# A change to a kernel

A Trainium2 kernel in raw Bass. Each change is traced through the code before it is run; then its result is given, and at the end why.

## The inputs

From the reference program:

~~~python
D_MODEL = 1024
BATCH = 1
SEQ = 256
DEPTH = 2
CHUNK = 64
N_MEM = 256
NORM_EPS = 1e-6
NEG_BIG = -1e30
GATE_CLIP = 60.0
MIX_WIDTH = D_MODEL
POOL_WIDTH = MIX_WIDTH // 2
POOL_WINDOWS = (2, 4, 8, 16)
POOL_GROUPS = len(POOL_WINDOWS)
POOL_GROUP_DIM = POOL_WIDTH // POOL_GROUPS
REC_WIDTH = MIX_WIDTH - POOL_WIDTH
REC_EXPAND = 128
REC_HEADS = REC_WIDTH // REC_EXPAND
REC_HEAD_DIM = REC_WIDTH // REC_HEADS
ATT_HEADS = 16
ATT_HEAD_DIM = MIX_WIDTH // ATT_HEADS
BAND_CHUNKS = 8
BAND = (BAND_CHUNKS + 1) * CHUNK
REL_CLIP = 256
MEM_HEADS = 4
MEM_HEAD_DIM = D_MODEL // MEM_HEADS
FF_DIM = 4 * D_MODEL
N_EVEN = (DEPTH + 1) // 2
N_ODD = DEPTH // 2
N_A_LAYERS = DEPTH // 2
N_B_LAYERS = DEPTH - N_A_LAYERS
HEAD_DIM = 64
SB_HEADS = D_MODEL // HEAD_DIM
SWA_Q_HEADS = D_MODEL // HEAD_DIM
SWA_KV_HEADS = 4
SWA_GROUP = SWA_Q_HEADS // SWA_KV_HEADS
WINDOW = 128
Q_BLOCK = 128
D_FF = 2816
ROPE_THETA = 10000.0
RMS_EPS = 1e-6
FFN_RES_SCALE = 0.5
def setup_inputs(seed=0):
    out = dict(first_inputs(seed))
    for name, value in second_inputs(seed + 1).items():
        if name != "x":
            out[name + "_2"] = value
    return out
def setup_inputs(seed=0):
    import zlib
    import numpy as np
    out = dict(_drawn_inputs(seed))
    spreads = {}
    factors = {'rec_out_gain': 2.774,
     'rel_bias': 4.163,
     'ffn1_norm_2': 8.0,
     'mix_norm_2': 8.0,
     'ffn2_norm_2': 8.0,
     'kv_norm_2': 8.0,
     'swa_sinks_2': 200.0,
     'final_norm_2': 23.749}
    for name, (base, spread) in spreads.items():
        noise = np.random.default_rng([zlib.crc32(name.encode()), seed]).standard_normal(out[name].shape)
        drawn = base * np.exp(spread * noise) if base else spread * noise
        out[name] = __import__('jax').numpy.asarray(drawn.astype(out[name].dtype))
    for name, factor in factors.items():
        out[name] = (out[name] * factor).astype(out[name].dtype)
    return out
~~~

## The kernel

This version passes the check below. Parts that the changes do not touch are left out, as marked.

~~~python
from contextlib import ExitStack
import numpy as np
import concourse.bass as bass
from concourse import mybir
P = 128
S = 256
TB = S // P
D = 1024
KT = D // P
CH = 256
RAW = 3
RING = 3
# ... lines 13 to 16 left out
REL = 256
# ... lines 18 to 24 left out
PAIRS = 8
HALVED = 2
PARTS = ("v0", "v1", "q0", "k0", "q1", "k1", "q2", "k2", "q3", "k3", "v2", "v3")
SCORES_BEHIND = {4: 0, 5: 1, 6: 2, 7: 3, 8: 4, 9: 5, 10: 6, 11: 7}
# ... lines 29 to 37 stand in the diff
    t = {}
    t["ident"] = np.eye(P)
    t["after"] = (i[:, None] > i[None, :])
    t["upto"] = (i[:, None] <= i[None, :])
    span, pair = [], []
    for m in LEVELS:
# ... lines 44 to 49 left out
        same = (i[:, None] // (2 * m)) == (i[None, :] // (2 * m))
# ... lines 51 to 88 left out
def build(nc, a, out):
# ... lines 90 to 96 left out
    ctx = ExitStack()
    def sb(name, shape, dt=f32):
        return ctx.enter_context(nc.sbuf_tensor(name, shape, dt))
    def sem(name):
        return ctx.enter_context(nc.semaphore(name))
    with ctx:
        raw = sb("raw", [P, RAW, 2048])
        w_hi = sb("w_hi", [P, RING, 2048], f32r)
        w_lo = sb("w_lo", [P, RING, 2048], f32r)
        x = sb("x", [P, TB, D])
        xn = sb("xn", [P, TB, D])
        at_hl = sb("at_hl", [P, KT, 2, S], f32r)
        mem_hl = sb("mem_hl", [P, KT, 2, S], f32r)
        at_h, at_l, mem_h, mem_l = (t[:, :, i, :] for t in (at_hl, mem_hl) for i in range(2))
# ... lines 111 to 113 left out
        ident = sb("ident", [P, P])
# ... lines 115 to 120 left out
        Y = ctx.enter_context(nc.psum_tensor("Y", [P, 4, 512], f32))
        C = ctx.enter_context(nc.psum_tensor("C", [P, 4, 512], f32))
        used = [0]
        def room(cols, start=None):
# ... lines 125 to 128 left out
        def tiles(ap, n):
            return ap.rearrange("p (a b) -> p a b", a=n)
# ... lines 131 to 147 left out
        flat = "p a b -> p (a b)"
# ... lines 149 to 158 left out
        SEEN = 3 * P
        front = room(2 * SEEN + 4 * S)
# ... lines 161 to 164 left out
        pr = [pr_all[:, i * 2 * S:(i + 1) * 2 * S] for i in range(3)]
        pT = [pT_all[:, i * 2 * S:(i + 1) * 2 * S] for i in range(3)]
# ... lines 167 to 173 left out
        rot = [room(2 * S) for _ in range(2)]
# ... lines 175 to 183 left out
        relu = [front[:, i * 2 * S:(i + 1) * 2 * S] for i in range(3)]
        full = pr
        total = pT
        loaded = [sem(f"loaded{i}") for i in range(RAW)]
        hi_split = sem("hi_split")
# ... lines 189 to 194 stand in the diff
        guessed = sem("guessed")
        x_ready = sem("x_ready")
        xn_ready = sem("xn_ready")
        xt_ready = sem("xt_ready")
        at_hi = sem("at_hi")
        at_lo = sem("at_lo")
# ... lines 201 to 206 left out
        hid_hi = sem("hid_hi")
# ... lines 208 to 238 left out
        probs_copied = sem("probs_copied")
# ... lines 240 to 242 left out
        turned, rotated = sem("turned"), sem("rotated")
# ... lines 244 to 259 left out
        def wide_col(name, l, c):
            part, first = c % 2 * 512, c // 2 * 512
# ... lines 262 to 267 left out
        even_cols = [("w_in_ab", 0, c, "T" if c in (2, 3) else "N" if c in (8, 9) else "W", "at")
# ... lines 269 to 287 left out
        qkv_to = [wide(vt, int(part[1])) if part[0] == "v" else halves(qT if part[0] == "q" else kT, int(part[1])) for part in PARTS]
        kv_to = [wide(vt, 0), halves(kT, 0)]
        q_to = [halves(qT, c) for c in range(4)]
# ... lines 291 to 317 left out
        def counts(s):
            if s[0] == "norm":
                return dict(norm=1, rms=s[1] != "same", xn=2, turned=4 * (s[1] != "out"))
# ... lines 321 to 331 stand in the diff
                return dict(chunk=4, y=1)
            if s[0] == "relu_ff":
                return dict(chunk=2 * N_REL, y=1, copied=N_REL, hid=N_REL, hid_hi=N_REL, front=1, summed=N_REL - 1)
            if s[0] == "swiglu":
                return dict(chunk=3 * N_GLU, y=1, copied=N_GLU, up=N_GLU - 1, hid=N_GLU, front=1, summed=N_GLU - 1)
# ... lines 337 to 353 stand in the diff
            if s[0] in ("post", "meanwhile"):
                gain_done.append((x_ready, at.x + TB))
            if s[0] in ("norm", "even_cols", "meanwhile"):
# ... lines 357 to 363 stand in the diff
        def stick_bank(h):
            return C[:, h % 4, :]
        def halves_of(pair):
            return C[:, 2 * pair:2 * pair + 2, :].rearrange("p i (a n) -> p i n a", a=2)
        front_bank = C[:, 0, :]
        f_h, f_l = (t[:, 0:4, :] for t in (at_h, at_l))
        hid_pairs = [t.rearrange("p a (b c) -> p (a b) c", c=S) for t in (hid_h, hid_l)]
        def att_pair(k, i):
# ... lines 372 to 388 stand in the diff
            def load(src, slot, at, first=False):
                if not first:
                    sp.wait_ge(lo_split, at - RAW + 1)
                sp.dma_start(raw[:, slot, :].rearrange("p (k n) -> p k n", k=src.shape[1]), src) \
                    .then_inc(loaded[slot], 16)
            def load_halves(src, n):
                to = raw[:, n, :].rearrange("p (k n) -> p k n", k=KT)
                sp.dma_start(to[:, 0:4, :], src[:, 0:4, :]).then_inc(half_in[n], 16)
                sp.dma_start(to[:, 4:8, :], src[:, 4:8, :]).then_inc(loaded[n], 16)
# ... lines 398 to 400 left out
            for s, at in before:
                n = at.chunk
                if s[0] in ("mem_att", "even_cols", "kv_cols", "meanwhile"):
                    for i, spec in enumerate(s[1]):
# ... lines 405 to 408 left out
                        if s[0] == "even_cols" and i == RAW:
                            sp.dma_start(mem_x, a["mem"][0].rearrange("(b p) d -> p b d", p=P)).then_inc(mem_in, 16)
# ... lines 411 to 423 left out
                elif s[0] == "relu_ff":
                    l, end = s[1], n + 2 * N_REL - 1
                    load(col("w_ff1", l, 0), n % RAW, n)
                    with nc.sync.Fori(0, (N_REL - 1) // 3) as t:
                        for j in range(3):
                            up, down = n + 1 + 2 * j, n + 2 + 2 * j
# ... lines 430 to 443 left out
                elif s == ("norm", "out"):
                    for b in range(TB):
                        for i in range(2):
                            sp.wait_ge(xn_ready, 2 * (at.xn + b) + i + 1)
                            part = slice(i * 512, (i + 1) * 512)
# ... lines 449 to 451 left out
        def _(pool):
# ... lines 453 to 457 left out
            def scale(k, share_no):
# ... lines 459 to 464 left out
            for s, at in before:
# ... lines 466 to 492 left out
                elif s[0] == "att" and s[1] == "band":
# ... lines 494 to 497 left out
                    def load_bias(p):
# ... lines 499 to 502 left out
                        for q, keys in ((0, S), (64, 192)):
                            src = bass.AP(table.tensor, first + q, [[1, 64], [2 * REL + 1, 2], [1, keys]])
# ... lines 505 to 519 left out
        def _(act):
# ... lines 521 to 611 left out
            def copied(i, specs, to, at):
                if specs[i][3] == "W":
                    if to[i] is not None:
                        first = (i - 1) % 4
                        act.wait_ge(chunk_done, at.chunk + i + 1)
# ... lines 617 to 637 stand in the diff
                n = len(specs)
                for i in range(n):
                    hi(at.chunk + i + AHEAD)
                    if n > 2 and i == n - 1:
                        norm_hi("at", then, Y)
                    copied(i, specs, to, at)
                    if i == 0:
                        norm_guess("at", then)
                if n == 2:
                    norm_hi("at", then, Y)
            def kv_cols_(to, at):
                for i in range(2):
# ... lines 650 to 652 left out
                    act.wait_ge(chunk_done, at.chunk + i + 1)
                    nc.scalar.activation(to[i], tiles(Y[:, 3 * i, :], 2), ACT.Copy).then_inc(cols_copied, 1)
# ... lines 655 to 657 left out
            def front_out(at):
                act.wait_ge(front_turned, at.front + 1)
                return nc.scalar.activation(hid_h[:, 0, :], Y[:, 2, :], ACT.Copy)
            def relu_ff(at):
                n = at.chunk
                def units(j, t=None):
                    step = (lambda v: v) if t is None else (lambda v: t * 3 + v)
                    act.wait_ge(up_summed, step(at.summed + j))
                    nc.scalar.activation(relu[j % 3], total[j % 3], ACT.Relu).then_inc(cols_copied, 1)
                    act.wait_ge(cols_copied, step(at.copied + j + 1))
# ... lines 668 to 711 left out
            def contexts(i, at, kind):
                if kind == "stick":
                    act.wait_ge(weights_used, 2 * i + 2)
                else:
                    act.wait_ge(probs_used, at.head + (i + 1 if kind == "mem" else 2 * i + 2))
                if kind == "mem":
                    nc.scalar.activation(at_h[:, 2 * i:2 * i + 2, :], tiles(ctx_bank(kind, i), 2), ACT.Copy).then_inc(ctx_hi, 1)
                elif kind == "band":
                    nc.scalar.activation(tiles(att_pair(0, i), 2), backwards(att_bank(i)), ACT.Copy).then_inc(ctx_hi, 1)
                else:
                    nc.scalar.activation(att_pair(0, i), att_bank(i), ACT.Copy).then_inc(ctx_hi, 1)
            def mem_att(specs, to, at):
                n, h0 = at.chunk, at.head
                def mem_exps(i):
# ... lines 726 to 728 left out
                    for b in range(TB):
                        j = 2 * i + b
                        last = nc.scalar.activation(pr[i % 3][:, b * S:(b + 1) * S], mem_bank(i)[:, b * S:(b + 1) * S], ACT.Exp,
                                                    bias=a_stat[:, 0, j:j + 1], scale=0.0625, accum_out=a_stat[:, 1, j:j + 1])
                    last.then_inc(probs_ready, 1)
                def mem_out(k):
# ... lines 735 to 741 stand in the diff
                copied(1, specs, to, at)
                hi(n + 4)
                mem_exps(0)
                copied(2, specs, to, at)
# ... lines 746 to 823 left out
            def att(kind, at):
# ... lines 825 to 839 left out
                            exps("band", SCORES_BEHIND[j - 1], at)
# ... lines 841 to 945 left out
        def _(dve):
# ... lines 947 to 958 left out
            def lo_part(n, i):
                dve.wait_ge(hi_split, n + 1)
                cols = slice(i * 1024, (i + 1) * 1024)
# ... lines 962 to 975 left out
            def rms(b, at, shift):
                j = 2 * at.rms + b
                guess, v4, part, r = (stat[:, k, j:j + 1] for k in (2, 3, 4, 6))
# ... lines 979 to 990 left out
            def norm_scale(to, at, blocks=range(TB), shift=0, parts=1):
                for b in blocks:
                    src = mem_x[:, b, :] if to == "mem" else x[:, b, :]
                    if to != "same":
                        rms(b, at, shift)
                    for i in range(parts):
                        cols = slice(i * D // parts, (i + 1) * D // parts)
                        scaled(src, b, at, to == "same", cols).then_inc(xn_ready, 2 // parts)
            def norm_lo(to, at, banks, blocks=range(TB), some=range(2)):
                h, l = (mem_h, mem_l) if to == "mem" else (at_h, at_l)
                for b in blocks:
                    for k in some:
                        dve.wait_ge(at_hi, at.turned + 2 * b + k + 1)
                        part = (slice(None), slice(4 * k, 4 * k + 4), slice(b * P, (b + 1) * P))
# ... lines 1005 to 1024 left out
            def post_add(b):
                V.tensor_tensor(x[:, b, :], x[:, b, :], xn[:, b, :], ALU.add).then_inc(x_ready, 1)
# ... lines 1027 to 1032 left out
            def post_ahead(at, then, banks):
# ... lines 1034 to 1041 left out
                lo_part(then.chunk - 1 + AHEAD, 1).then_inc(lo_split, 1)
                norm_lo("at", then, banks, [1])
            def add_ahead(factor, at, then):
                add(factor, at, [0])
                norm_scale("at", then, [0], 0, 2)
                add(factor, at, [1])
                norm_lo("at", then, C, [0])
# ... lines 1049 to 1061 stand in the diff
                        norm_lo("at", then, Y)
            def add(factor, at, blocks=range(TB)):
                for b in blocks:
                    if b == 0:
                        dve.wait_ge(y_ready, at.y)
                    else:
                        dve.wait_ge(chunk_done, at.chunk)
                    V.scalar_tensor_tensor(x[:, b, :], Y[:, 2 * b:2 * b + 2, :].rearrange(flat), factor, x[:, b, :],
                                           ALU.mult, ALU.add).then_inc(x_ready, 1)
# ... lines 1071 to 1076 stand in the diff
            def relu_ff(at):
                n = at.chunk
                def units(j, t=None):
                    dve.wait_ge(chunk_done, n + 2 * j if t is None else t * 6 + (n + 2 * j))
                    V.reduce_sum(tiles(total[j % 3], 2), halves_of(j % 2), X).then_inc(up_summed, 1)
                    dve.wait_ge(hid_hi, at.hid_hi + j + 1 if t is None else t * 3 + (at.hid_hi + j + 1))
# ... lines 1083 to 1098 left out
            def swiglu(at):
                n = at.chunk
                def units(j, t=None):
                    step = (lambda k, v: v) if t is None else (lambda k, v: t * k + v)
                    dve.wait_ge(chunk_done, step(6, n + 3 * j + 1))
                    V.reduce_sum(tiles(total[1], 2), halves_of(1), X).then_inc(up_summed, 1)
                    dve.wait_ge(cols_copied, step(2, at.copied + j + 1))
                    dve.wait_ge(up_summed, step(2, at.summed + j))
                    up = total[1]
# ... lines 1108 to 1138 left out
            def contexts(i, at, kind):
                dve.wait_ge(ctx_hi, at.ctx + i + 1)
                if kind == "mem":
                    V.tensor_tensor(at_l[:, 2 * i:2 * i + 2, :], tiles(ctx_bank(kind, i), 2),
                                    at_h[:, 2 * i:2 * i + 2, :].bitcast(f32), ALU.subtract).then_inc(ctx_lo, 1)
# ... lines 1144 to 1148 left out
            def mem_att(at):
                n, h0 = at.chunk, at.head
                def mem_max(i):
# ... lines 1152 to 1157 left out
                    V.tensor_scalar(a_stat[:, 0, two], a_stat[:, 4, two], -0.0625, None, ALU.mult).then_inc(scores_max, 1)
                def mem_shares(k):
                    two = slice(2 * k, 2 * k + 2)
                    dve.wait_ge(probs_ready, h0 + k + 1)
                    again(V.reciprocal(a_stat[:, 2, two], a_stat[:, 1, two]))
                    for b in range(TB):
                        p = pr[k % 3][:, b * S:(b + 1) * S]
# ... lines 1165 to 1177 stand in the diff
                mem_shares(3)
                for i in range(4):
                    contexts(i, at, "mem")
            def maxima(kind, p, at, bank):
                h0 = at.head
# ... lines 1183 to 1186 left out
                for h in (2 * p, 2 * p + 1):
# ... lines 1188 to 1190 left out
                    for b, (first, end) in enumerate(SEEN_BLOCKS):
                        if kind == "band":
                            added, size = bias[p % 2][:, h % 2 * S + (1 - b) * P:h % 2 * S + S], 1.0
                        else:
                            added, size = mask[:, first:end], 0.125
# ... lines 1196 to 1200 left out
                if kind == "swa":
# ... lines 1202 to 1204 left out
                    V.tensor_tensor(tiles(a_stat[:, 3, four], 2), m, sink[0], ALU.add).then_inc(scores_max, 2)
                else:
                    V.tensor_scalar(a_stat[:, 0, four], a_stat[:, 4, four], -1.0, None, ALU.mult).then_inc(scores_max, 2)
# ... lines 1208 to 1270 left out
            def keeps(p):
                for h in (2 * p, 2 * p + 1):
                    dve.wait_ge(soft_ready, h + 1)
                    V.scalar_tensor_tensor(pair_pr[p % 3][:, h % 2, :], stick_bank(h)[:, 0:SEEN], 0.0, band_sc[h % 4],
                                           ALU.max, ALU.add).then_inc(keep_ready, 1)
# ... lines 1276 to 1280 left out
                    V.tensor_tensor(keep_l[p % 2][:, h % 2, :], pair_pr[p % 3][:, h % 2, :], keep_h[p % 2][:, h % 2, :].bitcast(f32),
                                    ALU.subtract).then_inc(keep_lo, 1)
            def att(kind, at):
                if kind == "band":
# ... lines 1285 to 1290 stand in the diff
                        if kind == "band":
                            maxima("band", p, at, lambda h: C[:, h % 2, :])
                        else:
                            fold(p)
                    if kind == "band" and j - 1 in TURNS_BEHIND:
# ... lines 1296 to 1305 left out
            def rope_(t, c, done, bank=None):
                turned_to = Y[:, c if bank is None else bank, :]
                cos, sin = (rope[:, i:i + 1, :].broadcast_to([P, 2, S]) for i in range(2))
                dve.wait_ge(turned, done + c + 1)
# ... lines 1310 to 1313 left out
                V.tensor_tensor(halves(t, c), tiles(rot[0], 2), tiles(rot[1], 2), ALU.add).then_inc(rotated, 1)
            def rope_keys(at):
                dve.wait_ge(swa_in, 16 * 7)
                V.tensor_scalar(sinks[:, 16:32], sinks[:, 0:16], -1.0, None, ALU.mult).then_inc(sink_ready, 1)
# ... lines 1318 to 1367 left out
            def even(at):
# ... lines 1369 to 1405 left out
                for b in range(TB):
                    r = h_stat[:, 6, 4 * b:4 * b + 4][:, :, None].broadcast_to([P, 4, P])
                    again(V.tensor_tensor(tiles(xn[:, b, 0:512], 4), tiles(C[:, 2 + b, :], 4), r, ALU.mult))
                    V.tensor_tensor(xn[:, b, 0:512], xn[:, b, 0:512], g_t[:, b, :], ALU.mult).then_inc(rec_normed, 1)
                for b in range(TB):
                    dve.wait_ge(rec_hi, b + 1)
                    part = (slice(None), slice(4, 8), slice(b * P, (b + 1) * P))
                    V.tensor_tensor(at_l[part], tiles(C[:, b, :], 4), at_h[part].bitcast(f32), ALU.subtract).then_inc(rec_lo, 1)
                    if b == 0:
                        lo(at.chunk + 1 + AHEAD)
            for i, (s, at) in enumerate(before):
# ... lines 1417 to 1424 left out
                elif s[0] in ("post", "add") and net[i + 1] == ("norm", "ahead"):
                    continue
                elif s[0] == "norm":
                    norm(s[1], at)
                elif s[0] == "post":
                    post(at)
# ... lines 1431 to 1437 stand in the diff
                    kv_cols_(at)
                elif s[0] == "even_cols":
                    even_cols_(len(s[1]), at)
# ... lines 1441 to 1453 left out
        def _(pe):
            mm = nc.tensor.matmul
            def split_ready(n, t=None):
                pe.wait_ge(lo_split, n + 1 if t is None else t * 6 + (n + 1))
            def front_part(n, h, l, b, to, split, passes=(0, 2, 1)):
                wh, wl = (w[:, n % RING, :].rearrange("p (k c) -> p k c", k=KT) for w in (w_hi, w_lo))
                part = slice(b * P, (b + 1) * P)
                for j in passes:
# ... lines 1462 to 1465 left out
                    for k in range(KT):
                        if j != 1 and k % 4 == 0:
                            pe.wait_ge(at_hi if j == 0 else at_lo, split + 2 * b + k // 4 + 1)
# ... lines 1469 to 1486 left out
            def pair_chunk(n, hl, pair, t=None, some=range(2)):
                wh, wl = (w[:, n % RING, :].rearrange("p (k c) -> p k c", k=KT) for w in (w_hi, w_lo))
# ... lines 1489 to 1513 left out
            def col_chunk(n, kind, h, l, bank, t=None, split=None, some=range(2)):
                split_ready(n, t)
                if split is not None:
                    pe.wait_ge(at_lo, split + 1)
                wh, wl = (w[:, n % RING, :].rearrange("p (k c) -> p k c", k=KT) for w in (w_hi, w_lo))
                for i in some:
                    part = slice(i * P, (i + 1) * P)
                    to = bank[:, i * S:(i + 1) * S]
                    if kind == "T":
                        passes = [((wh[:, k, part], h[:, k, :]), (wh[:, k, part], l[:, k, :]), (wl[:, k, part], h[:, k, :]))
                                  for k in range(KT)]
                    else:
                        passes = [((h[:, k, part], wh[:, k, :]), (h[:, k, part], wl[:, k, :]), (l[:, k, part], wh[:, k, :]))
                                  for k in range(KT)]
                    order = [(k, j) for k in range(KT) for j in range(3)]
                    if split is not None:
                        order = [(k, j) for j in ((0, 2, 1) if kind == "T" else (0, 1, 2)) for k in range(KT)]
                    for step, (k, j) in enumerate(order):
                        if split is not None and step % 4 == 0 and (kind == "N" or i == 0) and step // KT != 1:
                            pe.wait_ge(at_hi if step < KT else at_lo, split + (2 * i if kind == "N" else 2) + k // 4 + 1)
# ... lines 1534 to 1539 stand in the diff
                for b in range(TB):
                    for k in range(4):
                        tokens = (slice(None), 4 * part + k, slice(b * P, (b + 1) * P))
                        for still, moving, j in ((h, wh, 0), (h, wl, 1), (l, wh, 2)):
                            last = mm(banks[:, b, :], still[tokens], moving[:, k, :],
                                      start=part == 0 and k == 0 and j == 0, stop=part == 1 and k == 3 and j == 2)
                last.then_inc(chunk_done, 1)
            def wide_front(n, at, banks, turn):
                split = at.turned - 4
                def part(i, b, j):
                    wh, wl = (w[:, (n + i) % RING, :].rearrange("p (k c) -> p k c", k=4) for w in (w_hi, w_lo))
                    if j == 1:
                        pe.wait_ge(lo_split, n + i + 1)
                    else:
                        pe.wait_ge(hi_split, n + i + 1)
                        pe.wait_ge(at_lo if j == 2 else at_hi, split + 2 * b + i + 1)
# ... lines 1556 to 1570 left out
            def col_halves(n, bank, at=None):
                wh, wl = (w[:, n, :].rearrange("p (k c) -> p k c", k=KT) for w in (w_hi, w_lo))
                for i in range(2):
                    part = slice(i * P, (i + 1) * P)
                    for step, (half, j) in enumerate(((0, 0), (1, 0), (0, 2), (0, 1), (1, 2), (1, 1))):
# ... lines 1576 to 1579 left out
                        if at is not None:
                            pe.wait_ge(at_lo if j == 2 else at_hi, at.turned - 4 + 2 * i + half + 1)
# ... lines 1582 to 1585 left out
                last.then_inc(chunk_done, 1)
            def row_chunk(n, h, l, first, end, t=None, blocks=range(TB), parts=range(2)):
                split_ready(n, t)
                wh, wl = (w[:, n % RING, :].rearrange("p (k c) -> p k c", k=2) for w in (w_hi, w_lo))
                for b in blocks:
                    for k in parts:
                        part = slice(b * P, (b + 1) * P)
# ... lines 1593 to 1596 left out
                    if b == 1 and 1 in parts:
                        last.then_inc(chunk_done, 1)
                    elif end:
                        last.then_inc(y_ready, 1)
            def cols(specs, at, some=None):
                for i in range(len(specs)) if some is None else some:
# ... lines 1603 to 1611 stand in the diff
                    if at.chunk + i < HALVED:
                        col_halves(i, Y[:, 2, :] if i == 0 else C[:, i, :], at if i == 0 else None)
                        continue
                    col_chunk(at.chunk + i, kind, h, l, C[:, i % 4, :], split=at.turned - 4 if src == "at" and i == 0 else None)
# ... lines 1616 to 1621 stand in the diff
                cols(specs, at, range(n, len(specs)))
            def out_part(at, r, blocks, parts=range(2)):
                h, l = hid_pairs if r < 2 else (at_h, at_l)
                row_chunk(at.chunk + r, [h[:, 2 * r + k, :] for k in range(2)], [l[:, 2 * r + k, :] for k in range(2)],
                          r == 0, r == 3, blocks=blocks, parts=parts)
            def rows(at, some):
# ... lines 1628 to 1630 left out
                for r in some:
                    pe.wait_ge(ctx_lo, at.ctx + r - 3)
# ... lines 1633 to 1657 left out
            def relu_ff(at, same):
                n = at.chunk
                def up(j, t=None):
                    pair_chunk(n + 2 * j - 1, at_hl, j % 2, t)
                def down(j, t=None, blocks=range(TB), parts=range(2)):
# ... lines 1663 to 1672 stand in the diff
                    pair_chunk(n + 1, at_hl, 1, some=[0])
                    front_turn(at)
                    pair_chunk(n + 1, at_hl, 1, some=[1])
                else:
# ... lines 1677 to 1679 left out
                    front_part(n, at_h, at_l, 1, front_bank, split, range(3)).then_inc(chunk_done, 1)
                    pair_block(n + 1, at_hl, 1, 1)
                    front_turn(at)
                    pair_lo(n + 1, at_hl, 1).then_inc(chunk_done, 1)
# ... lines 1684 to 1697 left out
            def swiglu(at, same):
                n = at.chunk
                h, l = (mem_h, mem_l) if same else (at_h, at_l)
                hl = mem_hl if same else at_hl
# ... lines 1702 to 1722 left out
                front_part(n, h, l, 1, Y[:, 0, :], split).then_inc(chunk_done, 1)
                front_part(n + 1, h, l, 1, Y[:, 1, :], split).then_inc(chunk_done, 1)
# ... lines 1725 to 1727 left out
                if at.rot > 0:
                    pe.wait_ge(rotated, at.rot)
# ... lines 1730 to 1741 left out
                down(N_GLU - 2, None, [1], [1])
                down(N_GLU - 1, None, [1])
            def half_of(t, h):
                return t[64 * (h % 2):64 * (h % 2) + 64, h // 2, :]
# ... lines 1746 to 1752 stand in the diff
                        for k in range(2):
                            last = mm(mem_bank(i)[:, b * S:(b + 1) * S], qT[:, 2 * i + k, b * P:(b + 1) * P],
                                      mem_kT[:, 2 * i + k, :], start=k == 0, stop=k == 1)
# ... lines 1756 to 1766 stand in the diff
                    for half in range(2):
                        for kb in range(2):
                            first = k * S + half * P
# ... lines 1770 to 1776 stand in the diff
                cols(specs, at, [3])
                mem_turn(0)
                mem_scores(2)
                mem_turn(1)
# ... lines 1781 to 1787 left out
                pe.wait_ge(ctx_lo, at.ctx + 2)
            def scores(kind, p, at, bank):
                for b, (first, end) in enumerate(SEEN_BLOCKS):
                    for h in (2 * p, 2 * p + 1):
                        keys = half_of(kT, h) if kind == "band" else kdup[64 * (h % 2):64 * (h % 2) + 64, h // 4, :]
# ... lines 1793 to 1796 left out
            def turns(p, at):
                for h in (2 * p, 2 * p + 1):
                    pe.wait_ge(probs_scaled, at.head + h + 1)
                    if h >= 2:
                        pe.wait_ge(probs_copied, at.head + h - 1)
# ... lines 1802 to 1898 left out
            def suffixes(p):
                if p == 0:
                    pe.wait_ge(sums_rounded, 1)
                for h in (2 * p, 2 * p + 1):
                    to = stick_bank(h)
                    for part, done, end in ((keep_h[p % 2][:, h % 2, :], keep_hi, False),
                                            (keep_l[p % 2][:, h % 2, :], keep_lo, True)):
                        pe.wait_ge(done, h + 1)
                        mm(to[:, 0:S], suffix_r, part[:, 0:S], start=False, stop=False, skip_group_check=True)
                        mm(to[:, S:SEEN], suffix_r, part[:, S:SEEN], start=False, stop=end, skip_group_check=True)
# ... lines 1909 to 1915 stand in the diff
                              r == 0, r == 3, blocks=blocks)
# ... lines 1917 to 1934 stand in the diff
                        if 2 <= p < 5 or p == 7:
                            pe.wait_ge(ctx_lo, at.ctx + p - 1)
# ... lines 1937 to 1943 stand in the diff
                            if p >= 1:
                                pe.wait_ge(scores_scaled, at.head + 2 * p)
                            scores("band", p, at, lambda h: C[:, h % 2, :])
# ... lines 1947 to 1954 left out
            def rope_(t, c, bank):
                mm(Y[:, bank, :], turn_c, halves(t, c), start=True, stop=True).then_inc(turned, 1)
            def rope_keys(at):
                pe.wait_ge(cols_copied, at.copied)
# ... lines 1959 to 1966 left out
            def double(at):
                pe.wait_ge(rotated, at.rot)
# ... lines 1969 to 2000 left out
            def even(at):
                pe.wait_ge(decays_ready, 1)
                pe.wait_ge(keys_copied, 1)
                def two_sums(l):
                    pe.wait_ge(level_exp, l)
                    for h in range(4):
                        for b in range(TB):
                            part = (slice(None), 2 * b + h // 2, slice(h % 2 * P, (h % 2 + 1) * P))
# ... lines 2009 to 2013 left out
                for l in range(2 + len(LEVELS)):
# ... lines 2015 to 2031 left out
                    if l == 0:
                        pe.wait_ge(cols_copied, at.copied)
                        for b in range(TB):
                            part = slice(b * P, (b + 1) * P)
# ... lines 2036 to 2041 left out
                    if l >= 1:
# ... lines 2043 to 2047 left out
                        for b in range(1 if l == 1 else TB):
                            for h in range(4):
                                keys = qk[:, h, 0:P] if l == 1 else qk[:, h, b * P:(b + 1) * P]
# ... lines 2051 to 2133 left out
~~~

## The check

Each version is built for the chip and then run in the instruction-level simulator with its race detector on. The run must end, and the outputs must be finite and agree with the reference within bounds. A version can fail by a data race, a semaphore race, a deadlock, NaN or inf, wrong values, a read of memory that it has not written, or a refusal by the build. The simulator fills memory that was never written with NaN and refuses most reads of bytes that still belong to an earlier tile.

## Change 1, to the kernel above

~~~diff
--- before.py
+++ after.py
@@ -29,9 +29,9 @@
 TURNS_BEHIND = {5: 0, 6: 1, 7: 2, 8: 3, 9: 4, 10: 5, 11: 6, 12: 7}
 CONTEXTS_BEHIND = {6: (0,), 7: (1,), 9: (2,), 10: (3,), 11: (4,), 12: (5,), 13: (6, 7)}
 class Counts:
-    def __init__(self, norm, rms, xn, turned, x, y, chunk, copied, hid, hid_hi, up, head, ctx, rot, front, summed):
+    def __init__(self, norm, rms, xn, turned, x, y, chunk, copied, hid, hid_hi, up, head, ctx, rot, front, summed, added):
         self.norm, self.rms, self.xn, self.turned, self.x, self.y = norm, rms, xn, turned, x, y
-        self.chunk, self.copied = chunk, copied
+        self.chunk, self.copied, self.added = chunk, copied, added
         self.hid, self.hid_hi, self.up, self.head, self.ctx, self.rot, self.front, self.summed = hid, hid_hi, up, head, ctx, rot, front, summed
 def constants():
     i = np.arange(P)
@@ -189,6 +189,7 @@
         lo_split = sem("lo_split")
         chunk_done = sem("chunk_done")
         cols_copied = sem("cols_copied")
+        half_done, half_copied, cols_added = sem("half_done"), sem("half_copied"), sem("cols_added")
         up_used = sem("up_used")
         y_ready = sem("y_ready")
         squared = sem("squared")
@@ -321,11 +322,12 @@
             if s[0] == "post":
                 return dict(norm=1, rms=1, x=2)
             if s[0] == "meanwhile":
-                return dict(norm=2, rms=2, x=2, xn=2, turned=4, chunk=len(s[1]), copied=len(s[1]))
+                keys = sum(spec[3] == "T" for spec in s[1])
+                return dict(norm=2, rms=2, x=2, xn=2, turned=4, chunk=len(s[1]), copied=len(s[1]) - keys, added=keys)
             if s[0] == "add":
                 return dict(x=2)
             if s[0] == "mem_att":
-                return dict(chunk=4, copied=4, head=4, ctx=4)
+                return dict(chunk=4, added=4, head=4, ctx=4)
             if s[0] == "even_cols":
                 return dict(norm=1, rms=1, xn=2, turned=4, chunk=len(s[1]), copied=len(s[1]))
             if s[0] == "rows":
@@ -337,17 +339,18 @@
             if s[0] == "swa":
                 return dict(chunk=8, copied=4, rot=4, y=1, ctx=PAIRS, head=2 * PAIRS)
             if s[0] == "att":
-                return dict(chunk=16, copied=12, y=1, ctx=PAIRS, head=2 * PAIRS * (s[1] == "band"))
+                return dict(chunk=16, copied=4, added=16, y=1, ctx=PAIRS, head=2 * PAIRS * (s[1] == "band"))
             if s[0] == "kv_cols":
                 return dict(chunk=len(s[1]), copied=len(s[1]), rot=1)
             return {}
         before, so_far = [], dict(norm=0, rms=0, xn=0, turned=0, x=0, y=0, chunk=0, copied=0, hid=0,
-                                  hid_hi=0, up=0, head=0, ctx=0, rot=0, front=0, summed=0)
+                                  hid_hi=0, up=0, head=0, ctx=0, rot=0, front=0, summed=0, added=0)
         for s in net:
             before.append((s, Counts(**so_far)))
             for k, v in counts(s).items():
                 so_far[k] += v
         N_CHUNKS = so_far["chunk"]
+        att_added = [at.added for s, at in before if s[0] == "att"]
         REL_TURNS, GLU_TURNS = (N_REL - 2) // 3, (N_GLU - 2) // 2
         gain_done = []
         for s, at in before:
@@ -357,7 +360,7 @@
                 gain_done.append((xn_ready, 2 * (at.xn + TB)))
         def behind_post(at):
             return Counts(at.norm + 1, at.rms + 1, at.xn, at.turned, at.x + 2, at.y, at.chunk, at.copied, at.hid,
-                          at.hid_hi, at.up, at.head, at.ctx, at.rot, at.front, at.summed)
+                          at.hid_hi, at.up, at.head, at.ctx, at.rot, at.front, at.summed, at.added)
         SEEN_BLOCKS = ((0, P), (P, SEEN))
         def backwards(ap):
             return ap.rearrange("p (a b) -> p a b", b=P)[:, :, ::-1]
@@ -372,17 +375,26 @@
             return hid_pairs[k][:, i, :] if i < 6 else (at_h, at_l)[k][:, i, :]
         def part_bank(i):
             return Y[:, i % 2, :]
-        def qkv_bank(i):
-            return Y[:, (i + 1) % 2, :]
         def value_banks(kind):
-            return [Y[:, 2 * b, :] if kind == "stick" else C[:, 2 + b, :] for b in range(TB)]
+            return [Y[:, 1, :], C[:, 0, :]] if kind == "stick" else [C[:, b, :] for b in range(TB)]
+        def first_halves(at):
+            return 8 if at.added == att_added[1] else 0
+        def two_banks(i):
+            return C[:, i % 2 * 2:i % 2 * 2 + 2, :]
+        def turn_bank(k):
+            return C[:, k % 2, :]
+        def qkv_half(j, i, kind):
+            to, parts, size = qkv_to[j][:, i, :], [Y[:, i, k * S:(k + 1) * S] for k in range(2)], 64 ** -0.5 if PARTS[j][0] == "q" else 1.0
+            if kind == "band" and PARTS[j][0] == "q":
+                return backwards(to), [tiles(part, 2) for part in parts], size
+            return to, parts, size
         def att_bank(p):
             return Y[:, 2 + p % 2, 0:S] if p < 5 else C[:, (p - 5) % 2, 0:S]
         def mem_bank(i):
             return Y[:, 2 + i % 2, :]
         def ctx_bank(kind, i):
             if kind == "mem":
-                return Y[:, i, :] if i < 2 else C[:, i - 2, :]
+                return Y[:, i, :] if i < 2 else C[:, i, :]
         block = ctx.enter_context(nc.Block())
         @block.sync
         def _(sp):
@@ -617,21 +629,30 @@
                         nc.scalar.activation(to[i], C[:, first:first + 2, :], ACT.Copy).then_inc(cols_copied, 2)
                     return
                 act.wait_ge(chunk_done, at.chunk + i + 1)
-                f = ACT.Silu if specs is even_cols and i < 2 else ACT.Copy
-                src = Y[:, 2, :] if specs is even_cols and i == 0 else C[:, i % 4, :]
+                if specs is not even_cols:
+                    nc.scalar.activation(to[i], two_banks(i)[:, :, 0:S], ACT.Copy).then_inc(half_copied, 1)
+                    return
+                f = ACT.Silu if i < 2 else ACT.Copy
+                src = Y[:, 2, :] if i == 0 else C[:, i % 4, :]
                 nc.scalar.activation(to[i], tiles(src, 2), f).then_inc(cols_copied, 1)
             def part_copied(i, kind, at):
                 if i == 0:
                     return
-                act.wait_ge(chunk_done, at.chunk + i + 1)
                 if i == 1:
+                    act.wait_ge(chunk_done, at.chunk + 2)
                     for b in range(TB):
                         nc.scalar.activation(vt[:, b, 0:512], value_banks(kind)[b], ACT.Copy).then_inc(cols_copied, 1)
-                    return
-                to, src, size = qkv_to[i], tiles(qkv_bank(i), 2), 64 ** -0.5 if PARTS[i][0] == "q" else 1.0
-                if kind == "band" and PARTS[i][0] == "q":
-                    to, src = backwards(to.rearrange(flat)), tiles(qkv_bank(i), 4)
-                nc.scalar.activation(to, src, ACT.Copy, scale=size).then_inc(cols_copied, 1)
+                elif PARTS[i][0] == "v":
+                    act.wait_ge(chunk_done, at.chunk + i + 1)
+                    nc.scalar.activation(qkv_to[i], tiles(part_bank(i), 2), ACT.Copy).then_inc(cols_copied, 1)
+                else:
+                    for k in range(2):
+                        if k == 0:
+                            act.wait_ge(half_done, first_halves(at) + i - 1)
+                        else:
+                            act.wait_ge(chunk_done, at.chunk + i + 1)
+                        to, parts, size = qkv_half(i, k, kind)
+                        nc.scalar.activation(to, parts[0], ACT.Copy, scale=size).then_inc(half_copied, 1)
             def meanwhile(specs, to, at, behind_rows):
                 then = behind_post(at)
                 post(at, behind_rows)
@@ -735,7 +756,7 @@
                     act.wait_ge(probs_turned, h0 + k + 1)
                     if k >= 2:
                         act.wait_ge(probs_used, h0 + k - 1)
-                    nc.scalar.activation(pT[k % 2], C[:, 2 + k % 2, :], ACT.Copy).then_inc(probs_copied, 1)
+                    nc.scalar.activation(pT[k % 2], turn_bank(k), ACT.Copy).then_inc(probs_copied, 1)
                 hi(n + 2)
                 copied(0, specs, to, at)
                 hi(n + 3)
@@ -1049,13 +1070,16 @@
                 norm_scale("at", then, [1], 0, 2)
                 lo(then.chunk - 1 + AHEAD)
                 norm_lo("at", then, C, [1])
-            def meanwhile(n, at):
-                then = behind_post(at)
+            def meanwhile(specs, to, at):
+                then, n = behind_post(at), len(specs)
                 post(at, True)
                 for i in range(n):
                     if n == 2 and i == 1:
+                        added(1, to, at)
                         norm_lo("at", then, Y)
                     lo(at.chunk + i + AHEAD)
+                    if specs[i][3] == "T" and not (n == 2 and i == 1):
+                        added(i, to, at)
                     if i == 0:
                         norm_scale("at", then)
                     if n > 2 and i == n - 1:
@@ -1071,6 +1095,14 @@
             def cols(first, n, at):
                 for i in range(first, n):
                     lo(at.chunk + i + AHEAD)
+            def added(i, to, at):
+                dve.wait_ge(half_copied, at.added + i + 1)
+                V.tensor_tensor(to[i], two_banks(i)[:, :, S:2 * S], to[i], ALU.add).then_inc(cols_added, 1)
+            def part_added(i, kind, at):
+                for k in range(2):
+                    dve.wait_ge(half_copied, at.added + 2 * (i - 2) + k + 1)
+                    to, parts, size = qkv_half(i, k, kind)
+                    V.scalar_tensor_tensor(to, parts[1], size, to, ALU.mult, ALU.add).then_inc(cols_added, 1)
             def front_out(at, turned_hi, count):
                 dve.wait_ge(turned_hi, count)
                 V.tensor_tensor(hid_l[:, 0, :], Y[:, 2, :], hid_h[:, 0, :].bitcast(f32), ALU.subtract).then_inc(hid_lo, 1)
@@ -1165,13 +1197,17 @@
                         last = V.tensor_scalar(p, p, a_stat[:, 2, 2 * k + b:2 * k + b + 1], None, ALU.mult)
                     last.then_inc(probs_scaled, 1)
                 lo(n + 2)
+                added(0, q_to, at)
                 lo(n + 3)
+                added(1, q_to, at)
                 mem_max(0)
                 lo(n + 4)
                 mem_shares(0)
+                added(2, q_to, at)
                 mem_max(1)
                 lo(n + 5)
                 mem_shares(1)
+                added(3, q_to, at)
                 mem_max(2)
                 mem_max(3)
                 mem_shares(2)
@@ -1285,6 +1321,8 @@
                     dve.wait_ge(bias_masked, 2)
                 for j in range(15):
                     p = SCORES_BEHIND.get(j - 1)
+                    if 3 <= j <= 10:
+                        part_added(j - 1, kind, at)
                     if j == 12:
                         contexts(4, at, kind)
                     if p is not None:
@@ -1431,7 +1469,7 @@
                 elif s[0] == "add":
                     add(s[1], at)
                 elif s[0] == "meanwhile":
-                    meanwhile(len(s[1]), at)
+                    meanwhile(s[1], s[2], at)
                 elif s[0] == "mem_att":
                     mem_att(at)
                 elif s[0] == "kv_cols":
@@ -1534,6 +1572,19 @@
                         last = mm(to, *passes[k][j], start=step == 0, stop=step == 3 * KT - 1)
                 if 1 in some:
                     last.then_inc(chunk_done, 1)
+            def two_chunk(n, hl, banks, turned=None, some=range(2)):
+                split_ready(n)
+                if turned is not None:
+                    pe.wait_ge(at_lo, turned)
+                wh, wl = (w[:, n % RING, :].rearrange("p (k c) -> p k c", k=KT) for w in (w_hi, w_lo))
+                for i in some:
+                    for k in range(KT):
+                        mm(tiles(banks[i], 2), wh[:, k, i * P:(i + 1) * P], hl[:, k, :, :], start=k == 0, stop=False)
+                    for k in range(KT):
+                        last = mm(banks[i][:, S:2 * S], wl[:, k, i * P:(i + 1) * P], hl[:, k, 0, :], start=False, stop=k == KT - 1)
+                if len(some) == 2:
+                    last.then_inc(chunk_done, 1)
+                return last
             def wide_chunk(n, h, l, banks, part):
                 split_ready(n)
                 wh, wl = (w[:, n % RING, :].rearrange("p (k c) -> p k c", k=4) for w in (w_hi, w_lo))
@@ -1603,9 +1654,19 @@
                     kind, src = specs[i][3:]
                     h, l = (mem_h, mem_l) if src == "mem" else (at_h, at_l)
                     if kind == "W":
-                        if i >= 4:
-                            pe.wait_ge(cols_copied, at.copied + i // 2 * 2 - 2)
+                        if i >= 4 and i % 2 == 0:
+                            keys = sum(spec[3] == "T" for spec in specs)
+                            if keys > 0:
+                                pe.wait_ge(cols_added, at.added + i - 1)
+                            else:
+                                pe.wait_ge(cols_copied, at.copied + i - 2)
                         wide_chunk(at.chunk + i, h, l, C[:, i // 2 * 2 % 4:i // 2 * 2 % 4 + 2, :], i % 2)
+                        continue
+                    if specs is not even_cols:
+                        if i >= 2:
+                            pe.wait_ge(cols_added, at.added + i - 1)
+                        two_chunk(at.chunk + i, mem_hl if src == "mem" else at_hl, [two_banks(i)[:, k, :] for k in range(2)],
+                                  at.turned if src == "at" and i == 0 else None)
                         continue
                     if i >= 4:
                         pe.wait_ge(cols_copied, at.copied + i - 3)
@@ -1616,6 +1677,7 @@
             def meanwhile(specs, at):
                 n = len(specs) if len(specs) == 2 else len(specs) - 1
                 pe.wait_ge(cols_copied, at.copied)
+                pe.wait_ge(cols_added, at.added)
                 cols(specs, at, range(n))
                 then = behind_post(at)
                 norm(then, Y)
@@ -1663,10 +1725,9 @@
                     pe.wait_ge(hid_lo, at.hid + j + 1 if t is None else t * 3 + (at.hid + j + 1))
                     end = j == N_REL - 1
                     row_chunk(n + 2 * N_REL - 1 if end else n + 2 * j + 2, *hidden(j % 3), t is None and j == 0, end, t, blocks, parts)
-                if same:
-                    pe.wait_ge(cols_copied, at.copied)
                 split = at.turned - 4
                 if same:
+                    pe.wait_ge(cols_added, at.added)
                     for b in range(TB):
                         last = front_part(n, at_h, at_l, b, front_bank, split, range(3))
                     last.then_inc(chunk_done, 1)
@@ -1746,7 +1807,7 @@
             def mem_att(specs, at):
                 h0 = at.head
                 def mem_scores(i):
-                    pe.wait_ge(cols_copied, at.copied + i + 1)
+                    pe.wait_ge(cols_added, at.added + i + 1)
                     if i >= 2:
                         pe.wait_ge(probs_ready, h0 + i - 1)
                     for b in range(TB):
@@ -1756,11 +1817,11 @@
                     last.then_inc(scores_ready, 1)
                 def mem_turn(k):
                     pe.wait_ge(probs_scaled, h0 + k + 1)
-                    pe.wait_ge(cols_copied, at.copied + 3 + k % 2)
+                    pe.wait_ge(cols_added, at.added + 3)
                     if k >= 2:
                         pe.wait_ge(probs_copied, h0 + k - 1)
                     for to, src in ((0, 0), (1, 2), (2, 1), (3, 3)):
-                        last = nc.tensor.transpose(C[:, 2 + k % 2, to * P:(to + 1) * P], pr[k % 3][:, src * P:(src + 1) * P], ident[:])
+                        last = nc.tensor.transpose(turn_bank(k)[:, to * P:(to + 1) * P], pr[k % 3][:, src * P:(src + 1) * P], ident[:])
                     last.then_inc(probs_turned, 1)
                 def mem_context(k):
                     pe.wait_ge(probs_copied, h0 + k + 1)
@@ -1770,7 +1831,9 @@
                             last = mm(ctx_bank("mem", k)[:, half * S:(half + 1) * S], vt[:, kb, first:first + P],
                                       pT[k % 2][:, kb * S:(kb + 1) * S], start=kb == 0, stop=kb == 1)
                     last.then_inc(probs_used, 1)
-                cols(specs, at, [0, 1])
+                cols(specs, at, [0])
+                pe.wait_ge(cols_copied, at.copied)
+                cols(specs, at, [1])
                 mem_scores(0)
                 cols(specs, at, [2])
                 mem_scores(1)
@@ -1909,7 +1972,7 @@
                         last = mm(to[:, P:S], minus_r, part[:, S:SEEN], start=False, stop=end, skip_group_check=True)
                     last.then_inc(suffix_ready, 1)
             def att(kind, specs, at):
-                n, c0 = at.chunk, at.copied
+                n, c0, a0 = at.chunk, at.copied, at.added
                 def att_rows(r, blocks=range(TB)):
                     pe.wait_ge(ctx_lo, at.ctx + 2 * r + 2)
                     row_chunk(n + 12 + r, [att_pair(0, 2 * r + k) for k in range(2)], [att_pair(1, 2 * r + k) for k in range(2)],
@@ -1917,18 +1980,26 @@
                 for j in range(14):
                     if j < 2:
                         if j == 0:
+                            if kind == "band":
+                                pe.wait_ge(cols_added, a0 - 1)
                             wide_front(n, at, value_banks(kind), kind == "stick")
+                    elif j < 10:
+                        for i in range(2):
+                            if j >= 3:
+                                pe.wait_ge(cols_added, a0 + 2 * (j - 3) + i + 1)
+                            elif i == 1:
+                                pe.wait_ge(cols_copied, c0 + 2)
+                            two_chunk(n + j, at_hl, [Y[:, k, :] for k in range(2)], some=[i])                                 .then_inc(half_done if i == 0 else chunk_done, 1)
                     elif j < 12:
-                        if j >= 3:
-                            pe.wait_ge(cols_copied, c0 + j - 1)
-                        col_chunk(n + j, specs[j][3], at_h, at_l, qkv_bank(j))
+                        pe.wait_ge(cols_added, a0 + 15 + j % 2)
+                        col_chunk(n + j, specs[j][3], at_h, at_l, part_bank(j))
                     else:
                         if j == 12:
-                            pe.wait_ge(cols_copied, c0 + 12)
+                            pe.wait_ge(cols_copied, c0 + 4)
                             pe.wait_ge(ctx_lo, at.ctx + 5)
                         att_rows(j - 12)
                     for p in CONTEXTS_BEHIND.get(j, ()):
-                        pe.wait_ge(cols_copied, c0 + PARTS.index(f"v{p // 2}") + 1)
+                        pe.wait_ge(cols_copied, c0 + p // 2 + 1)
                         pe.wait_ge(weights_ready if kind == "stick" else probs_copied, (0 if kind == "stick" else at.head) + 2 * p + 2)
                         if p in (5, 6):
                             pe.wait_ge(weights_ready if kind == "stick" else scores_scaled, 14 if kind == "stick" else at.head + 16)
@@ -1937,7 +2008,7 @@
                         context(p, att_bank(p), lambda h: h, weights_used if kind == "stick" else probs_used)
                     if j in SCORES_BEHIND:
                         p = SCORES_BEHIND[j]
-                        pe.wait_ge(cols_copied, c0 + PARTS.index(f"k{p // 2}") + 1)
+                        pe.wait_ge(cols_added, a0 + p // 2 * 4 + 4)
                         if kind == "stick":
                             stick_scores(p)
                         else:
~~~

### Trace

1. The hunks in order.
- `Counts` gains `added`.
- New semaphores `half_done`, `half_copied`, `cols_added`.
- `counts`: meanwhile gets `added=keys`, mem_att gets `added=4`, att gets `copied=4, added=16`. `even_cols` is untouched and has no `added`.
- `so_far` starts `added=0`; `att_added` lists the bases of the att stages; `behind_post` passes `at.added`.
- Helpers: `value_banks` moves to Y1/C0 (stick) or C0/C1 (band). `two_banks(i)` is C0,C1 or C2,C3. `turn_bank` is C0/C1, and `ctx_bank` for mem 2,3 is C2,C3. `qkv_half` is new.
- ACT: `copied` and `part_copied` copy the first half of each bank and raise `half_copied`; mem turns are read from `turn_bank`.
- DVE: `added` and `part_added` add the second half in place and raise `cols_added`. They are placed in meanwhile, mem_att and att.
- PE: new `two_chunk`; new waits in `cols`, meanwhile, relu_ff, mem_att and att.

2. `two_chunk` arithmetic. `mm(tiles(banks[i], 2), wh[...], hl[:, k, :, :], start=k == 0 ...)` streams 2 x 256 = 512 columns into one bank, which is the limit of one bank. Columns 0:256 get wh·h and 256:512 get wh·l. The second loop adds wl·h to `banks[i][:, S:2*S]` with `start=False`, so the written bits from the first pass make it accumulate. The sum of the halves is the old three-pass result. Each `start=True` clears its own bank only. `hl` is f32r and both parts are adjacent in `at_hl`. This closes.

3. `added` on DVE: `V.tensor_tensor(to[i], two_banks(i)[:, :, S:2 * S], to[i], ALU.add)` has one PSUM input and one SBUF input, within the Trainium skill's PSUM limit of one PSUM tensor input for a VectorE instruction. It waits on `half_copied`, raised by the ACT copy that wrote `to[i]` and read the same banks, so neither a bank collision nor a stale read follows.

4. mem_att, with base a = `at.added`. Chunk 0 goes to C0,C1 and chunk 1 to C2,C3. Chunk 2 waits `cols_added` a+1 (chunk 0 added). Chunk 3 waits a+2. `mem_turn` writes C0/C1 after a+3, when chunk 2 has been drained. `mem_scores(3)` waits a+4, but its place relative to the mem contexts in C2,C3 is in left-out lines. DVE orders added(0), added(1), mem_max(0), mem_shares(0), added(2): mem_shares(0) needs scores 0, which need only a+1. No cycle appears in the printed lines.

5. att counts. PARTS 2 to 9 are the eight q/k chunks, two halves each: 16 adds, equal to `added=16`. At j=2, i=0 there is no `cols_added` wait. At j=3, i=0 the wait is a0+1; at j=9, i=1 it is a0+14. For p=0 the scores wait is a0+4 (q0 and k0), and for p=7 it is a0+16. The first halves raise `half_done` 8 times per stage; ACT waits `first_halves(at) + i - 1`, which for i=2 to 9 is 1 to 8 in the first att stage and 9 to 16 in the second. The j=10 and j=11 chunks wait a0+15 and a0+16 for Y0 and Y1. `copied=4` matches v0,v1 (2) and v2,v3 (2). DVE's `part_added(j - 1)` for j=3 to 10 covers 2 to 9. The counts agree.

6. The W branch of PE `cols`. The new lines are:
`if i >= 4 and i % 2 == 0:`
`keys = sum(spec[3] == "T" for spec in specs)`
`if keys > 0: pe.wait_ge(cols_added, at.added + i - 1)`.
Which spec lists reach this? The test looks only for any "T" in the list. The next test, `if specs is not even_cols`, stands below this branch, and its W entries have left by `continue` before it. Can `even_cols` come through with keys > 0?

7. `even_cols` is built with `"T" if c in (2, 3) else "N" if c in (8, 9) else "W"`. Chunks 2 and 3 are T, so keys = 2, greater than 0. The remaining chunks 0, 1, 4, 5, 6, 7 are W: three pairs, each in `C[:, i // 2 * 2 % 4 ...]`. ACT treats indices 0 and 1 of this list as the Silu chunks through the non-W path, so only positions 2,3 could hold a W pair below 4. The exact order is in left-out lines, but six W entries cannot fit below index 4. At least one W entry therefore has an even i of 4 or more. Ten chunks follow from the column numbering of the comprehension.

8. Does this stage use `cols`? The branch `if at.chunk + i < HALVED: col_halves(i, Y[:, 2, :] if i == 0 ...)` inside `cols` fills exactly the Y2 bank that ACT reads for `even_cols` at i=0. It also fixes `at.chunk` = 0 for that stage, so it is the first chunk stage and `at.added` = 0.

9. Values. At i=4 the old line waited `cols_copied >= 2`. The new one waits `cols_added >= 0 + 4 - 1 = 3`; if the first such W is at i=6, it waits for 5. Who raises `cols_added`? Only `added` and `part_added`, called from DVE meanwhile, mem_att and att. DVE's `even_cols_(len(s[1]), at)` was not changed, and ACT raises `cols_copied` for this list, not `half_copied`. `counts` agrees, with no `added` for `even_cols`.

10. Could a later stage supply it? The first later `added` waits `half_copied >= 1`, which needs an ACT copy after `chunk_done` passes the whole of `even_cols`. PE raises `chunk_done` in program order and is parked at the wait, so the chunk never finishes. ACT waits for it, and DVE never gets a `half_copied`. The circle closes with `cols_added` at 0.

11. Remaining place: a meanwhile list with keys. Had it four T followed by four W, i=4 would ask a+3 (right for C0,C1), but i=6 would ask a+5 while only four adds exist, another stall. Its layout is left out, so this stays conditional. The att band wait `a0 - 1` fits a last T pair split over C0,C1 and C2,C3.

12. Weighing. The arithmetic, bank use and att counts hold up. The W wait in `cols` applies the key-add counter to `even_cols`, where nothing increments it. That stall comes in the first column stage and on every schedule, before any output is compared. The forecast is that PE stops for ever on `cols_added` and the run ends in a deadlock. The residual doubt is the unseen ordering and dispatch of that list.

Verdict before the run: it deadlocks (chance of passing: 8 in 100).

### Result

The version deadlocked.

~~~text
DeadlockException: Deadlock detected!
simulate(): machine quiescent with 15 timeline(s) still parked — deadlock:
  Core 0: ACT waits for PE, PE waits for DVE, DVE waits for ACT.
  The program has branches, so an instruction said to be still to come may never run.
  Core 0: ACT is stuck at I-882 (Activation, kernel.py:547): chunk_done (Sem105) is 4 and must be >= 5. PE I-5226 (Matmult, kernel.py:1595) would add 1, but com
~~~

## Trying a fix

Step 9 found it: PE's `wide_chunk` for `even_cols` index 4 awaits `cols_added` 3, hence ACT's `chunk_done` 4, not 5. The repair is to restore that list's `cols_copied` wait. Step 11's overrun, `i - 1` past `keys`, is the same slip, so the count is capped.

~~~diff
--- before.py
+++ after.py
@@ -1657,6 +1657,6 @@
                         if i >= 4 and i % 2 == 0:
                             keys = sum(spec[3] == "T" for spec in specs)
-                            if keys > 0:
-                                pe.wait_ge(cols_added, at.added + i - 1)
+                            if keys > 0 and specs is not even_cols:
+                                pe.wait_ge(cols_added, at.added + min(i - 1, keys))
                             else:
                                 pe.wait_ge(cols_copied, at.copied + i - 2)
~~~

`even_cols` again waits for `cols_copied` 2 at index 4, which its own copies supply. For four T chunks before W pairs, index 4 waits for three adds and index 6 for four, exactly the adds that free C0,C1 and C2,C3. The list layouts rest on left-out lines, and the new attention banks and counts have not run yet, so a hidden second fault remains the main risk; the patched waits themselves look sound. Chance of passing: 80 in 100.

The patched version passed the check.

The run confirms that `even_cols` gets past index 4 and that the added banks, adds and counts hold in the simulator; the patched version was not run on a chip. The patch cures the fault and gives up nothing of the change: `two_chunk` and the DVE adds stay. No run tested `min(i - 1, keys)` alone, so it is not proven to be needed; the list with four T entries before W pairs was a guess at left-out lines.

## Why change 1 failed

The rule is from the code: a wait for more than the count at which its stage begins needs a counter that this stage raises, or that a later stage can raise without first getting past this wait. Before the change the W branch asked for `cols_copied`, which ACT raises for this very list, so the bound was always supplied. The Trainium skill's hang page lists unsatisfiable semaphore waits as a cause of hangs, so a chip would hang too (not run).

The trace in hindsight. The forecast before the first run was right, and steps 7 to 10 decided it. Step 7 rested on the left-out order and on ten chunks inferred from the column numbers; the first run settles that the stall is at i = 4, not i = 6. Step 11's conditional second fault, a wait for five adds with four made, is bounded in the patched version by `min(i - 1, keys)`; whether such a list exists is not printed. The doubt in step 4 about `mem_scores(3)` is not touched by the failing run, which stops earlier; the patched version leaves those lines as they were and passes the check.

To carry over. When a wait in a helper shared by several stages moves to a new semaphore, check for each list that reaches it that its own stage raises that semaphore as often as the wait asks beyond the count at which the stage begins, or that a later stage can do so without first getting past the wait; a test on a property such as "has a T entry" may admit a list that still uses the old counter.
